# A change to a kernel

A Trainium2 kernel in raw Bass. Each change is traced through the code before it is run; then its result is given, and at the end why.

## The inputs

From the reference program:

~~~python
D_MODEL = 1024
BATCH = 1
SEQ = 1024
DEPTH = 2
DEC_BATCH = 8
DEC_SEQ = 8
PAST_LEN = 256
PAGE_SIZE = 128
N_A = DEPTH // 2
N_B = DEPTH - N_A
RET_HEADS = 8
RET_DK = D_MODEL // RET_HEADS
RET_DV = 2 * RET_DK
RET_QK_W = RET_HEADS * RET_DK
RET_V_W = RET_HEADS * RET_DV
RET_IN_W = 2 * RET_QK_W + 2 * RET_V_W
RET_CHUNK = 128
ROPE_BASE = 10000.0
SB_HEADS = 16
SB_DH = D_MODEL // SB_HEADS
SB_W = SB_HEADS * SB_DH
SB_IN_W = 2 * SB_W
SB_QBLOCK = 128
SB_BIAS_INIT = -6.0
EPS = 1e-6
kernel_name = "yoco_retention_stickbreaking_step"
F32 = jnp.float32
_drawn_inputs = setup_inputs
def setup_inputs(seed: int = 0) -> dict:
    key = jax.random.key(seed)
    ks = jax.random.split(key, 24)
    n_pages = PAST_LEN // PAGE_SIZE
    n_used = DEC_BATCH * n_pages
    n_pool = n_used + max(n_used // 4, 1)
    nrm = jax.random.normal
    page_table = jax.random.permutation(ks[0], n_pool)[:n_used].reshape(DEC_BATCH, n_pages).astype(jnp.int32)
    return {
        "x_prompt": nrm(ks[1], (BATCH, SEQ, D_MODEL), F32),
        "x_sample": nrm(ks[2], (DEC_BATCH, DEC_SEQ, D_MODEL), F32),
        "state_ret": 0.1 * nrm(ks[3], (N_A, DEC_BATCH, RET_HEADS, RET_DK, RET_DV), F32),
        "cache_k": nrm(ks[4], (n_pool, PAGE_SIZE, SB_HEADS, SB_DH), F32),
        "cache_v": nrm(ks[5], (n_pool, PAGE_SIZE, SB_HEADS, SB_DH), F32),
        "page_table": page_table,
        "c_prompt": nrm(ks[6], (BATCH, D_MODEL), F32),
        "c_sample": nrm(ks[7], (DEC_BATCH, D_MODEL), F32),
        "ada_w": nrm(ks[8], (DEPTH, D_MODEL, 3 * D_MODEL), F32) * D_MODEL ** -0.5,
        "ada_b": 0.01 * nrm(ks[9], (DEPTH, 3 * D_MODEL), F32),
        "norm_g": 1.0 + 0.05 * nrm(ks[10], (DEPTH, D_MODEL), F32),
        "ret_w_in": nrm(ks[11], (N_A, D_MODEL, RET_IN_W), F32) * D_MODEL ** -0.5,
        "ret_norm_g": 1.0 + 0.05 * nrm(ks[12], (N_A, RET_V_W), F32),
        "ret_w_out": nrm(ks[13], (N_A, RET_V_W, D_MODEL), F32) * RET_V_W ** -0.5,
        "kv_norm_g": 1.0 + 0.05 * nrm(ks[14], (D_MODEL,), F32),
        "w_kv": nrm(ks[15], (D_MODEL, 2 * SB_W), F32) * D_MODEL ** -0.5,
        "sb_q_g": 1.0 + 0.05 * nrm(ks[16], (N_B, SB_DH), F32),
        "sb_k_g": 1.0 + 0.05 * nrm(ks[17], (SB_DH,), F32),
        "sb_w_in": nrm(ks[18], (N_B, D_MODEL, SB_IN_W), F32) * D_MODEL ** -0.5,
        "sb_w_out": nrm(ks[19], (N_B, SB_W, D_MODEL), F32) * SB_W ** -0.5,
        "sb_bias": SB_BIAS_INIT + 0.5 * nrm(ks[20], (N_B, SB_HEADS), F32),
    }
def setup_inputs(seed=0):
    import zlib
    import numpy as np
    out = dict(_drawn_inputs(seed))
    spreads = {}
    factors = {'ret_norm_g': 2.675, 'sb_q_g': 42.999, 'sb_bias': 5.026}
    for name, (base, spread) in spreads.items():
        noise = np.random.default_rng([zlib.crc32(name.encode()), seed]).standard_normal(out[name].shape)
        drawn = base * np.exp(spread * noise) if base else spread * noise
        out[name] = __import__('jax').numpy.asarray(drawn.astype(out[name].dtype))
    for name, factor in factors.items():
        out[name] = (out[name] * factor).astype(out[name].dtype)
    return out
~~~

## The kernel

This version passes the check below. Parts that the changes do not touch are left out, as marked.

~~~python
import math
from contextlib import ExitStack
import concourse.bass as bass
from concourse import mybir
from concourse.alu_op_type import AluOpType as ALU
ACT = mybir.ActivationFunctionType
AX = mybir.AxisListType
F32 = mybir.dt.float32
F32R = mybir.dt.float32r
I32 = mybir.dt.int32
P = 128
D = 1024
KD = D // P
SEQ = 1024
NPT = SEQ // P
NT = NPT + 1
DB, DS = 8, 8
NS = DB * DS
# ... lines 19 to 22 left out
H = 8
DK, DV = 128, 256
AH = 16
DH = 64
NB = 512
EPS = 1e-6
FAR = -2.0 ** 30
def semaphores(nc, ctx, prefix):
    made = []
    def sem(name):
        made.append(nc.alloc_semaphore(f"{prefix}_{name}"))
        return made[-1]
# ... lines 35 to 39 left out
def rows(t):
    return P if t < NPT else NS
class Count:
    def __init__(self):
        self.base, self.n, self.turn, self.per = 0, 0, None, 0
# ... lines 45 to 52 left out
        self.base, self.n, self.turn, self.per = self.base + self.n, 0, turn, per
    def leave(self, turns):
        assert self.n == self.per, (self.n, self.per)
        self.base, self.n, self.turn = self.base + turns * self.per, 0, None
def build_program(nc, t_in, t_out):
    ctx = ExitStack()
    with ctx:
        persist = Persistent(nc, ctx, t_in)
        with ExitStack() as layer:
            h = Modulated(nc, layer)
            head = HeadWeights(nc, layer)
            opening(nc, t_in, persist, h, head)
            first = FirstWeights(nc, "ro", t_in["ret_w_out"][0], H * DV // P)
# ... lines 66 to 74 stand in the diff
        output(nc, t_in, t_out, persist, first, x)
class Persistent:
    def __init__(self, nc, ctx, t_in):
        def sb(name, shape, dt=F32):
            return ctx.enter_context(nc.sbuf_tensor(name, shape, dt))
        self.ident = sb("ident", [P, P])
        self.gain = sb("gain", [P, 3, KD, NC])
        self.shift = sb("shift", [P, 3, KD, NC])
# ... lines 83 to 88 left out
        self.eps = sb("eps", [P, 1])
        self.retained = nc.dram_tensor("retained", (H * DV, NT * P), F32, kind="Internal").ap()
        self.q_rows = nc.dram_tensor("q_rows", (NT * P, D), F32, kind="Internal").ap()
        self.g_cols = nc.dram_tensor("g_cols", (D, NT * P), F32, kind="Internal").ap()
        self.x_mid = nc.dram_tensor("x_mid", (NT * P, D), F32, kind="Internal").ap()
        self.attended = nc.dram_tensor("attended", (D, NT * P), F32, kind="Internal").ap()
class Modulated:
    def __init__(self, nc, ctx):
        self.hi = ctx.enter_context(nc.sbuf_tensor("rt_h_hi", [P, KD, SEQ + 2 * NS], F32R))
        self.lo, self.raw = overlaid(nc, ctx, "rt_h_lo", "rt_h_raw", [P, KD, SEQ])
        self.raw_s = ctx.enter_context(nc.sbuf_tensor("rt_h_raw_s", [P, KD, NS], F32))
# ... lines 100 to 104 left out
        self.at = at = at_top(nc, 2 * KD * (QKV + DV) * 4)
# ... lines 106 to 109 left out
        self.w_hi = nc.alloc_sbuf_tensor_at("rt_w_hi", [P, KD, QKV], F32R, offset=at)
        self.w_lo = nc.alloc_sbuf_tensor_at("rt_w_lo", [P, KD, QKV], F32R, offset=at + KD * QKV * 4)
        self.w_raw = nc.alloc_sbuf_tensor_at("rt_w_raw", [P, KD, QKV], F32, offset=at + KD * QKV * 4)
# ... lines 113 to 117 left out
def opening(nc, t_in, ps, h, head):
    ctx = ExitStack()
    with ctx:
        def sb(name, shape, dt=F32):
            return ctx.enter_context(nc.sbuf_tensor(f"op_{name}", shape, dt))
        sem = semaphores(nc, ctx, "op")
        CGS = 4
        GW = 32
        AR, XR = 4, 4
# ... lines 127 to 132 left out
        bias = sb("bias", [P, NB])
        mod = sb("mod", [P, NB])
        ada = sb("ada", [P, AR, SP_COLS])
        squares = sb("squares", [P, D])
        small = sb("small", [P, 3, NT])
        ss, root, rstd = small[:, 0], small[:, 1], small[:, 2]
        xn = sb("xn", [P, 2, D])
        x_ring = sb("x_ring", [P, XR, D])
        assert nc.sbuf_base <= head.at + 2 * KD * DV * 4
        def bank(name, n=1):
            return ctx.enter_context(nc.psum_tensor(f"op_{name}", [P, n, NB], F32))
        tr, acc, tr_c, tr_v, tr_m = bank("tr", 4), bank("acc"), bank("tr_c"), bank("tr_v"), bank("tr_m")
# ... lines 145 to 149 left out
        squared, rooted, inverted, scaled, turned, taken = (sem("squared"), sem("rooted"), sem("inverted"), sem("scaled"),
                                                            sem("turned"), sem("taken"))
        ada_used, added, mod_turned = sem("ada_used"), sem("added"), sem("mod_turned")
# ... lines 153 to 208 left out
            def turn(t):
                r = rows(t)
                pe.wait_ge(scaled, t + 1)
                if t >= 2:
                    pe.wait_ge(taken, 2 * (t - 1))
                for k in range(KD):
                    dst = tr[:, 2 * (t % 2) + k // 4, (k % 4) * P:(k % 4) * P + r]
                    last = nc.tensor.transpose(dst, xn[0:r, t % 2, k * P:(k + 1) * P], ps.ident[0:r, 0:r])
                last.then_inc(turned, 1)
# ... lines 218 to 235 left out
        def _(dve):
# ... lines 237 to 244 left out
            def scale(t):
# ... lines 246 to 252 left out
            def take(t):
                r = rows(t)
                dve.wait_ge(turned, t + 1)
# ... lines 256 to 274 left out
            nc.vector.tensor_tensor(mod[:], acc[:, 0, :], bias[:], ALU.add).then_inc(added, 1)
            dve.wait_ge(mod_turned, 1)
            m = tr_m[:, 0, :].rearrange("p (k c r) -> p c k r", k=4, c=CGS)[:, :, :, 0:NC]
            def by_half(buf):
                return buf.rearrange("p (c k) r -> p c k r", c=2)
            nc.vector.tensor_copy(by_half(ps.shift[:, 0]), m[:, 0:2])
# ... lines 281 to 318 stand in the diff
            for k in range(KD):
# ... lines 320 to 327 stand in the diff
            if t < NPT:
                for k in range(KD):
                    last = nc.vector.tensor_scalar(full[:, q % 2, k, :], tr(q)[:, k, :], ps.gain[:, sets[n], k, 0:1],
                                                   ps.shift[:, sets[n], k, 0:1], ALU.mult, ALU.add)
                last.then_inc(full_ready, 1)
            else:
                each = [P, KD, DB, DS]
                cols = full[:, q % 2, :, 0:NS].rearrange("p k (b i) -> p k b i", b=DB)
                nc.vector.tensor_tensor(cols, tr(q)[:, :, 0:NS].rearrange("p k (b i) -> p k b i", b=DB),
                                        ps.gain[:, sets[n], :, 1:NC].unsqueeze(3).to_broadcast(each),
                                        ALU.mult).then_inc(sample_scaled, 1)
# ... lines 339 to 355 stand in the diff
        if before is not None:
            before(k)
        if t < NPT:
            cols = slice(t * P, (t + 1) * P)
            nc.tensor.matmul(dst, h_hi[:, k, cols], w_hi[:, k, :], start=k == 0, stop=False)
            nc.tensor.matmul(dst, h_hi[:, k, cols], w_lo[:, k, :], start=False, stop=False)
            last = nc.tensor.matmul(dst, h_lo[:, k, cols], w_hi[:, k, :], start=False, stop=k == KD - 1)
        else:
            nc.tensor.matmul(dst, h_hi[:, k, SEQ:SEQ + 2 * NS], w_hi[:, k, :], start=k == 0, stop=False)
            last = nc.tensor.matmul(dst, h_hi[:, k, SEQ:SEQ + 2 * NS], w_lo[:, k, :], start=False, stop=k == KD - 1)
    return last
SLOTS = NT + 3
def retention_heads(nc, t_in, t_out, ps, h_in, w_of, first):
    ctx = ExitStack()
    with ctx:
        def sb(name, shape, dt=F32):
            return ctx.enter_context(nc.sbuf_tensor(f"rt_{name}", shape, dt))
        sem = semaphores(nc, ctx, "rt")
        h_hi, h_lo, h_raw, h_raw_s = h_in.hi, h_in.lo, h_in.raw, h_in.raw_s
        R = 3
# ... lines 376 to 382 left out
        raw = sb("raw", [P, R, 2, DK])
# ... lines 384 to 394 left out
        GATES = 5
# ... lines 396 to 403 left out
        squares = sb("squares", [P, DV])
        ss = sb("ss", [P, NT])
        root = sb("root", [P, NT])
        rstd = sb("rstd", [P, NT])
        g_hi, g_lo, g_raw = w_of.g_hi, w_of.g_lo, w_of.g_raw
        w_hi, w_lo, w_raw = w_of.w_hi, w_of.w_lo, w_of.w_raw
        assert nc.sbuf_base <= w_of.at
        def bank(name, n=1):
            return ctx.enter_context(nc.psum_tensor(f"rt_{name}", [P, n, NB], F32))
        acc, acc_g = bank("acc", 2), bank("acc_g", 2)
        tr, sc, out, st = bank("tr"), bank("sc"), bank("out"), bank("st")
        consts = sem("consts")
        g_loaded, old_loaded = sem("g_loaded"), sem("old_loaded")
        w_hi_s, w_lo_s, g_hi_s, g_lo_s = sem("w_hi"), sem("w_lo"), sem("g_hi"), sem("g_lo")
        projected, projected_g = sem("projected"), sem("projected_g")
        taken, taken_g, rotated, turned = sem("taken"), sem("taken_g"), sem("rotated"), sem("turned")
        turned_out, scored, masked, attended = sem("turned_out"), sem("scored"), sem("masked"), sem("attended")
        o_taken, state_ready, new_ready = sem("o_taken"), sem("state_ready"), sem("new_ready")
        rooted, inverted, gated, stored, cleared = sem("rooted"), sem("inverted"), sem("gated"), sem("stored"), sem("cleared")
# ... lines 423 to 426 left out
        h_full, h_hi_s, h_lo_s = sem("h_full"), sem("h_hi"), sem("h_lo")
# ... lines 428 to 509 left out
            def turn(h, t):
                pe.wait_ge(rotated, after(h, t))
                pe.wait_ge(turned_out, freed(h, t, 1))
                if t == 0:
                    pe.wait_ge(o_out, h * TURNS + 1)
                for n in range(2):
                    last = nc.tensor.transpose(tr[:, 0, n * P:(n + 1) * P], rot[:, t % R, n, :], ps.ident[:])
                last.then_inc(turned, 1)
# ... lines 518 to 585 left out
                    def before(k, t=t):
                        if t == 0 and k % 2 == 0:
                            pe.wait_ge(w_lo_s, h * 4 + (k // 2 + 1))
                        if t < NPT and t % 2 == 0:
                            pe.wait_ge(h_lo_s, (t // 2) * KD + k + 1)
# ... lines 591 to 891 left out
    def __init__(self, u, hh, c0, n, first, last, b=None):
        self.u, self.hh, self.c0, self.n, self.first, self.last, self.b = u, hh, c0, n, first, last, b
# ... lines 894 to 901 left out
        def sb(name, shape, dt=F32):
            nonlocal at
            made = nc.alloc_sbuf_tensor_at(f"sa_{name}", shape, dt, offset=at)
            at += -(-4 * math.prod(shape[1:]) // 32) * 32
            return made
# ... lines 907 to 914 left out
        self.bias = sb("bias", [P, 2])
# ... lines 916 to 928 left out
def attention(nc, t_in, t_out, ps, proj, first):
    ctx = ExitStack()
    with ctx:
        def sb(name, shape, dt=F32):
            return ctx.enter_context(nc.sbuf_tensor(f"pa_{name}", shape, dt))
        sem = semaphores(nc, ctx, "pa")
# ... lines 935 to 967 left out
        bias = sb("bias", [P, 2, AH])
# ... lines 969 to 983 left out
        def bank(name, n=1):
            return ctx.enter_context(nc.psum_tensor(f"pa_{name}", [P, n, NB], F32))
        z, wt, acc, kq, out = bank("z", 2), bank("wt", 2), bank("acc"), bank("kq"), bank("out", 2)
# ... lines 987 to 1439 left out
        def _(dve):
# ... lines 1441 to 1527 left out
            def finish_gates(t):
# ... lines 1529 to 1539 left out
                nc.vector.tensor_tensor(own, src, own, ALU.mult).then_inc(g_ready, 1)
# ... lines 1541 to 1559 left out
                    own_heads(sample_before(p, 4))
                if sample_before(p, 6) is not None:
                    gate_sample(sample_before(p, 6))
# ... lines 1563 to 1569 stand in the diff
            return ctx.enter_context(nc.sbuf_tensor(f"ro_{name}", shape, dt))
# ... lines 1571 to 1577 stand in the diff
        AR = 4
        w_hi = sb("w_hi", [P, SLOTS_W, NB], F32R)
        second_lo, second_raw = overlaid(nc, ctx, "ro_w_lo1", "ro_w_raw1", [P, KT, NB])
        w_lo, w_raw = [first.lo, second_lo], [first.raw, second_raw]
        a_hi = sb("a_hi", [P, 2, KT, P], F32R)
        a_lo, a_raw = overlaid(nc, ctx, "ro_a_lo", "ro_a_raw", [P, 2, KT, P])
        selector = sb("selector", [NC, P + NS])
# ... lines 1585 to 1590 stand in the diff
        a_loaded = [sem("a_loaded0"), sem("a_loaded1")]
        x_loaded, w_loaded, selector_loaded = [sem("x_loaded0"), sem("x_loaded1")], [sem("w_loaded0"), sem("w_loaded1")], sem("selector_loaded")
# ... lines 1593 to 1600 stand in the diff
        @block.sync
        def _(sp):
            def load_a(s):
# ... lines 1604 to 1606 left out
                sp.dma_start(a_raw[:, s % 2, :, 0:rows(t)], retained[:, :, t * P:t * P + rows(t)]).then_inc(a_loaded[s % 2], 16)
# ... lines 1608 to 1615 left out
            for s in range(2, len(steps)):
                load_a(s)
                if s == 3:
                    for q in range(2):
                        part = slice(KH * q, KH * (q + 1))
                        src = first.w.rearrange("(k p) n -> p k n", p=P)[:, part, NB:2 * NB]
# ... lines 1622 to 1627 stand in the diff
                rows_of = (slice(0, P), slice(P, P + NS))[part]
                if part:
                    pe.wait_ge(gate_taken, 2)
                else:
                    pe.wait_ge(selector_loaded, 16)
# ... lines 1633 to 1642 stand in the diff
                    if k % KH == 0:
                        pe.wait_ge(a_lo_s, HALVES * s + k // KH + 1)
                    hi, lo = w_hi[:, slot(n, k), :], w_lo[n][:, k, :]
                    nc.tensor.matmul(dst, a_hi[:, s % 2, k, :], hi, start=k == 0, stop=False)
                    last = nc.tensor.matmul(dst, a_hi[:, s % 2, k, :], lo, start=False, stop=t == NPT and k == KT - 1)
                    if t < NPT:
                        last = nc.tensor.matmul(dst, a_lo[:, s % 2, k, :], hi, start=False, stop=k == KT - 1)
# ... lines 1650 to 1657 stand in the diff
                nc.scalar.copy(a_hi[:, s % 2, ks, 0:r], a_raw[:, s % 2, ks, 0:r]).then_inc(a_hi_s, 1)
            def split_w(n, k):
                if n:
                    act.wait_ge(w_loaded[k // KH], 16)
                nc.scalar.activation(w_hi[:, slot(n, k), :], w_raw[n][:, k, :], ACT.Copy, scale=ps.ret_g[:, k:k + 1]).then_inc(hi_s, 1)
# ... lines 1663 to 1670 left out
            for s, (n, t) in enumerate(steps):
# ... lines 1672 to 1674 left out
                if s == 0:
                    act.wait_ge(gate_spread, 2)
                    nc.scalar.copy(gate_p[:], spread[:].rearrange("p a b -> p (a b)")).then_inc(gate_taken, 2)
                if s == 1:
                    act.wait_ge(gate_spread, 4)
                    nc.scalar.copy(gate_s[:], spread[0:NS].rearrange("p a b -> p (a b)")).then_inc(gate_taken, 1)
                if n == 0 and t == NPT - 2:
                    for k in range(AHEAD):
                        split_w(1, k)
                if n == 0 and t == NPT:
# ... lines 1685 to 1690 stand in the diff
                r, ks = rows(steps[s][1]), slice(KH * q, KH * (q + 1))
                dve.wait_ge(a_hi_s, HALVES * s + q + 1)
                hi, raw = a_hi[:, s % 2, ks, 0:r], a_raw[:, s % 2, ks, 0:r]
                dst = a_lo[:, s % 2, ks, :] if r == P else a_hi[:, s % 2, ks, NS:P]
                nc.vector.tensor_tensor(dst, raw, hi.bitcast(F32), ALU.subtract).then_inc(a_lo_s, 1)
            def rest_w(n, k):
# ... lines 1697 to 1708 stand in the diff
                    dve.wait_ge(x_loaded[n], 32)
                if t < NPT:
                    xs = x[:, t, cols]
                    nc.vector.tensor_tensor(scaled[:, s % 2, :], acc[:, s % AR, :], gate_p[:, cols], ALU.mult).then_inc(scaled_s, 1)
                    dve.wait_ge(scaled_s, s + 1)
                    nc.vector.tensor_tensor(xs, xs, scaled[:, s % 2, :], ALU.add).then_inc(added, 1)
                    return
                xs = x[0:NS, t, cols]
                dve.wait_ge(added, s)
                dve.wait_ge(gate_taken, 3)
# ... lines 1719 to 1722 left out
                nc.vector.tensor_tensor(xs, xs, scaled[0:NS, 0, :], ALU.add).then_inc(half_added, 1)
                dve.wait_ge(half_added, n + 1)
                nc.vector.tensor_tensor(xs, xs, scaled[0:NS, 1, :], ALU.add).then_inc(added, 1)
# ... lines 1726 to 1733 left out
            for s, (n, t) in enumerate(steps):
# ... lines 1735 to 1739 left out
                if n == 0 and t == NPT - 2:
                    for k in range(AHEAD):
                        rest_w(1, k)
# ... lines 1743 to 1750 stand in the diff
            return ctx.enter_context(nc.sbuf_tensor(f"kq_{name}", shape, dt))
        sem = semaphores(nc, ctx, "kq")
        def out_rows(name):
            return (t_out[name + "_prompt"][0].rearrange("s h d -> s (h d)"),
# ... lines 1755 to 1761 stand in the diff
        ss = sb("ss", [P, 2, HC])
        root = sb("root", [P, 2, HC])
        rstd = sb("rstd", [P, 2, HC])
# ... lines 1765 to 1771 stand in the diff
        hi_s, lo_s, made = sem("w_hi_s"), sem("w_lo_s"), sem("made")
        taken, squared, summed, rooted, normed, ready = (sem("taken"), sem("squared"), sem("summed"), sem("rooted"),
                                                         sem("normed"), sem("ready"))
# ... lines 1775 to 1779 left out
        w_kv, w_qg = t_in["w_kv"], t_in["sb_w_in"][0]
# ... lines 1781 to 1784 left out
        SWITCH, GATES = 4, 6
        steps = [(c, t) for c in range(len(chunks) - 1) for t in range(NT)]
        SPLITS = 4
        KS = KD // SPLITS
        LEAD = 4
        def normed_before(s):
            return len([1 for c, t in steps[:s] if chunks[c][2] is not None])
        def last_use(s):
            return 16 * (s // 2)
# ... lines 1794 to 1804 stand in the diff
                found.append((1, s - (SWITCH - 1) * NT))
            return found
# ... lines 1807 to 1809 left out
        xn_flat = xn[:].rearrange("p a b -> p (a b)")
        full_flat = full[:].rearrange("p a k c -> p (a k c)")
# ... lines 1812 to 1820 stand in the diff
        @block.sync
        def _(sp):
# ... lines 1823 to 1825 left out
                k, c0 = j % KD, (j // KD) * CG * NB
                sp.dma_start(ada_tile(j), t_in["ada_w"][1][k * P:(k + 1) * P, c0:c0 + CG * NB]).then_inc(ada_loaded[j % 2], 16)
# ... lines 1828 to 1838 stand in the diff
                    for j in range(2, KD + 2):
                        load_ada(j)
                elif c == 3:
# ... lines 1842 to 1844 left out
                    sp.dma_start(full_flat[0:NC, 0:2 * D], t_in["ada_b"][1:2, 0:2 * D].to_broadcast([NC, 2 * D])).then_inc(bias_loaded, 16)
            sp.wait_ge(x_stored, 32)
            sp.wait_ge(taken, len(steps))
            to = ps.g_cols[0:NB, SEQ:SEQ + NS].rearrange("(d p) c -> p d c", p=P)
            src = out[:, (len(steps) - 1) % 2, 0:4 * NS].rearrange("p (d c) -> p d c", d=4)
            sp.dma_start(to, src).then_inc(last_stored, 16)
# ... lines 1851 to 1867 stand in the diff
                else:
                    for d in range(4):
# ... lines 1870 to 1883 left out
                if s == ADA_ADD + 2:
                    pe.wait_ge(mod_added, 1)
                    for k in range(2 * KD):
                        last = nc.tensor.transpose(tr[:, 2, k * NC:(k + 1) * NC], xn_flat[0:NC, k * P:(k + 1) * P], ps.ident[0:NC, 0:NC])
                    last.then_inc(mod_turned, 1)
# ... lines 1889 to 1902 stand in the diff
                r = rows(t)
                act.wait_ge(made, s + 1)
                if chunks[c][2] is not None:
                    m = normed_before(s)
                    if m >= 2:
                        act.wait_ge(normed, m - 1)
                        act.wait_ge(summed, m - 1)
                    if t < NPT:
                        nc.scalar.activation(squares[:, m % 2, :], acc[:, s % 4, :], ACT.Square).then_inc(squared, 1)
                        nc.scalar.copy(y[:, m % 2, :], acc[:, s % 4, :]).then_inc(taken, 1)
                    else:
                        act.wait_ge(merged, c + 1)
                        nc.scalar.activation(squares[0:r, m % 2, :], y[0:r, m % 2, :], ACT.Square).then_inc(squared, 1)
                        act.sem_inc(taken, 1)
                    act.wait_ge(summed, m + 1)
                    nc.scalar.activation(root[0:r, m % 2, :], ss[0:r, m % 2, :], ACT.Sqrt, scale=1.0 / DH,
                                         bias=ps.eps[0:r]).then_inc(rooted, 1)
# ... lines 1920 to 1931 left out
                if 3 <= t < 3 + SPLITS and c + 1 < len(chunks):
                    split(c + 1, t - 3)
# ... lines 1934 to 1949 stand in the diff
                    rest_slot(dve, n, i)
                r = rows(t)
                if t == NPT:
                    dve.wait_ge(made, s + 1)
                    if chunks[c][2] is not None:
                        dve.wait_ge(normed, normed_before(s) - 1)
# ... lines 1956 to 1966 left out
                    nc.vector.tensor_tensor(dst, dst, two, ALU.add).then_inc(merged, 1)
                if chunks[c][2] is not None:
# ... lines 1969 to 1971 left out
                    dve.wait_ge(squared, m + 1)
                    nc.vector.tensor_reduce(ss[0:r, m % 2, :], heads(squares, m), AX.X, ALU.add).then_inc(summed, 1)
                    dve.wait_ge(rooted, m + 1)
                    nc.vector.reciprocal(rstd[0:r, m % 2, :], root[0:r, m % 2, :]).then_inc(own, 1)
# ... lines 1976 to 2006 left out
        def _(pool):
# ... lines 2008 to 2022 left out
            for n in range(2):
                pool.wait_ge(stored[n], 16 * len([s for s in range(len(steps) - 1) if s % 2 == n]))
# ... lines 2025 to 2027 left out
def at_top(nc, size):
    assert nc.sbuf_base <= nc.sbuf_top - size
    return nc.sbuf_top - size
def input_rows(t_in, t):
    return t_in["x_prompt"][0, t * P:(t + 1) * P, :] if t < NPT else t_in["x_sample"].rearrange("b i d -> (b i) d")
class FirstWeights:
    def __init__(self, nc, tag, w_rows, KT):
        self.w, self.KT = w_rows, KT
        at = at_top(nc, KT * NB * 4)
        self.lo = nc.alloc_sbuf_tensor_at(f"{tag}_w_lo0", [P, KT, NB], F32R, offset=at)
        self.raw = nc.alloc_sbuf_tensor_at(f"{tag}_w_raw0", [P, KT, NB], F32, offset=at)
    def load(self, sp, loaded):
        sp.dma_start(self.raw[:], self.w.rearrange("(k p) n -> p k n", p=P)[:, :, 0:NB]).then_inc(loaded, 16)
        sp.wait_ge(loaded, 16)
def overlaid(nc, ctx, name, raw_name, shape):
    at = nc.sbuf_base
# ... lines 2044 to 2051 stand in the diff
            self.w_hi.append(nc.alloc_sbuf_tensor_at(f"kq_w_hi{n}", [P, KD, NB], F32R, offset=at))
            at += KD * NB * 4
            self.w_lo.append(nc.alloc_sbuf_tensor_at(f"kq_w_lo{n}", [P, KD, NB], F32R, offset=at))
            self.w_raw.append(nc.alloc_sbuf_tensor_at(f"kq_w_raw{n}", [P, KD, NB], F32, offset=at))
# ... lines 2056 to 2074 stand in the diff
    with ctx:
        def sb(name, shape, dt=F32):
            return ctx.enter_context(nc.sbuf_tensor(f"ao_{name}", shape, dt))
        sem = semaphores(nc, ctx, "ao")
        NH = D // NB
        SPLITS = 4
        KS = KD // SPLITS
        AR = 4
        w_hi = sb("w_hi", [P, NH, KD, NB], F32R)
        second_lo, second_raw = overlaid(nc, ctx, "ao_w_lo1", "ao_w_raw1", [P, KD, NB])
        w_lo, w_raw = [first.lo, second_lo], [first.raw, second_raw]
# ... lines 2086 to 2093 left out
        acc = ctx.enter_context(nc.psum_tensor("ao_acc", [P, AR, NB], F32))
        spread = ctx.enter_context(nc.psum_tensor("ao_spread", [P, 2, NB], F32))
        a_loaded = [sem(f"a_loaded{t}") for t in range(NT)]
        x_loaded, w_loaded, selector_loaded = [sem("x_loaded0"), sem("x_loaded1")], sem("w_loaded"), sem("selector_loaded")
        hi_s, lo_s, a_hi_s, a_lo_s = sem("w_hi_s"), sem("w_lo_s"), sem("a_hi_s"), sem("a_lo_s")
        gate_spread, gate_taken = sem("gate_spread"), sem("gate_taken")
        made, scaled_s, half_added, added, stored = sem("made"), sem("scaled_s"), sem("half_added"), sem("added"), sem("stored")
# ... lines 2101 to 2247 left out
    half = DK // 2
# ... lines 2249 to 2289 left out
OUTPUTS = {"y_prompt": (1, SEQ, D), "y_sample": (DB, DS, D), "st_prompt": (1, 1, H, DK, DV),
# ... lines 2291 to 2299 left out
    t_in = {name: nc.dram_tensor("in_" + name, a.shape, mybir.dt.from_np(a.dtype), kind="ExternalInput").ap()
            for name, a in arrays.items()}
    t_out = {name: nc.dram_tensor("out_" + name, shape, F32, kind="ExternalOutput").ap() for name, shape in OUTPUTS.items()}
# ... lines 2303 to 2305 left out
~~~

## The check

Each version is built for the chip and then run in the instruction-level simulator with its race detector on. The run must end, and the outputs must be finite and agree with the reference within bounds. A version can fail by a data race, a semaphore race, a deadlock, NaN or inf, wrong values, a read of memory that it has not written, or a refusal by the build. The simulator fills memory that was never written with NaN and refuses most reads of bytes that still belong to an earlier tile. The race detector takes semaphore waits and drains, with what follows from them, as order. Queue order serves between TensorE's matmuls and transposes, except in the row-tile case below; on another engine it does not order a compute instruction's write after an earlier compute instruction's read, whatever the distance. It also counts as data races, when nothing orders them, two engines on one PSUM bank and 32-partition quadrant, reads included; two matmuls from different row tiles of one tiling mode into one bank and quadrant; and two Pool instructions in which different Q7 cores both read or both write the same 16 partitions, the cores being counted from each operand's start partition. A wait on an engine's compute instruction covers its earlier compute instructions. Most reads of SBUF or PSUM bytes last written under another tensor's name are refused, padding included.

## Change 1, to the kernel above

~~~diff
--- before.py
+++ after.py
@@ -66,9 +66,10 @@
             retention_heads(nc, t_in, t_out, persist, h, head, first)
         with ExitStack() as middle:
             x = middle.enter_context(nc.sbuf_tensor("x", [P, NT, D], F32))
-            retained_out(nc, t_in, persist, first, x)
+            rated = middle.enter_context(nc.sbuf_tensor("rated", [P, 3, NT], F32))
             proj = Projection(nc)
-            shared_kv_and_queries(nc, t_in, t_out, persist, x, proj)
+            retained_out(nc, t_in, persist, first, x, rated, proj)
+            shared_kv_and_queries(nc, t_in, t_out, persist, x, rated, proj)
         first = FirstWeights(nc, "ao", t_in["sb_w_out"][0], KD)
         attention(nc, t_in, t_out, persist, proj, first)
         x = ctx.enter_context(nc.sbuf_tensor("x_out", [P, NT, D], F32))
@@ -281,38 +282,45 @@
             for c in range(2):
                 nc.vector.scalar_tensor_tensor(ps.gain[:, 0, 4 * c:4 * c + 4, :], m[:, 2 + c], 1.0,
                                                vec_t[:, 4 * c:4 * c + 4].unsqueeze(2).to_broadcast([P, 4, NC]), ALU.add, ALU.mult)
-def tile_preparation(nc, ps, sem, sets, x, xn, full, squares, small, tr, hi, lo, x_ready, xn_free, h_free):
+def tile_preparation(nc, ps, sem, sets, x, xn, full, squares, small, tr, proj, xn_free, h_free):
     ss, root, rstd = small[:, 0], small[:, 1], small[:, 2]
     squared, rooted, inverted, scaled = sem("x_squared"), sem("x_rooted"), sem("x_inverted"), sem("x_scaled")
     turned, sample_scaled, full_ready = sem("turned_x"), sem("sample_scaled"), sem("full_ready")
     h_hi_s, h_lo_s = sem("h_hi_s"), sem("h_lo_s")
+    EARLY = proj.EARLY
+    unrated = [t for t in range(NT) if t not in proj.RATED]
+    def order(n, t):
+        return n * NT + t - EARLY
+    def here(n, t):
+        return (0 if n else EARLY) <= t < NT
     def act_slot(act, n, s):
-        t, q = s - 1, n * NT + s - 1
-        if 0 <= t < NT:
-            act.wait_ge(inverted, t + 1)
+        t = s - 1
+        if here(n, t):
+            q = order(n, t)
+            if t in unrated:
+                act.wait_ge(inverted, unrated.index(t) + 1)
             xn_free(act, n, t)
             if q >= 2:
                 act.wait_ge(turned, q - 1)
             nc.scalar.activation(xn[0:rows(t), q % 2, :], x(t), ACT.Copy, scale=rstd[0:rows(t), t:t + 1]).then_inc(scaled, 1)
-        if n == 0 and s < NT:
-            r = rows(s)
-            x_ready(act, s)
-            if s:
-                act.wait_ge(squared, s)
+        if n == 0 and s in unrated:
+            r, done = rows(s), unrated.index(s)
+            if done:
+                act.wait_ge(squared, done)
             nc.scalar.activation(squares[0:r], x(s), ACT.Square, accum_out=ss[0:r, s:s + 1]).then_inc(squared, 1)
-            act.wait_ge(squared, s + 1)
+            act.wait_ge(squared, done + 1)
             nc.scalar.activation(root[0:r, s:s + 1], ss[0:r, s:s + 1], ACT.Sqrt, scale=1.0 / D,
                                  bias=ps.eps[0:r]).then_inc(rooted, 1)
-        t, q = s - 2, n * NT + s - 2
-        if 0 <= t < NT:
-            r = rows(t)
+        t = s - 2
+        if here(n, t):
+            q = order(n, t)
             act.wait_ge(full_ready, q + 1)
             h_free(act, n, t)
-            nc.scalar.copy(hi[:, :, t * P:t * P + r], full[:, q % 2, :, 0:r]).then_inc(h_hi_s, 1)
+            nc.scalar.copy(proj.hi(t), full[:, q % 2, :, 0:rows(t)]).then_inc(h_hi_s, 1)
     def pe_slot(pe, n, s):
-        t, q = s - 1, n * NT + s - 1
-        if 0 <= t < NT:
-            r = rows(t)
+        t = s - 1
+        if here(n, t):
+            r, q = rows(t), order(n, t)
             pe.wait_ge(scaled, q + 1)
             if q >= 2:
                 pe.wait_ge(full_ready, q - 1)
@@ -320,8 +328,9 @@
                 last = nc.tensor.transpose(tr(q)[:, k, 0:r], xn[0:r, q % 2, k * P:(k + 1) * P], ps.ident[0:r, 0:r])
             last.then_inc(turned, 1)
     def dve_slot(dve, n, s):
-        t, q = s - 2, n * NT + s - 2
-        if 0 <= t < NT:
+        t = s - 2
+        if here(n, t):
+            q = order(n, t)
             dve.wait_ge(turned, q + 1)
             if q >= 2:
                 dve.wait_ge(h_lo_s, q - 1)
@@ -339,17 +348,15 @@
                 dve.wait_ge(sample_scaled, n + 1)
                 nc.vector.tensor_tensor(cols, cols, ps.shift[:, sets[n], :, 1:NC].unsqueeze(3).to_broadcast(each),
                                         ALU.add).then_inc(full_ready, 1)
-        if n == 0 and s < NT:
-            dve.wait_ge(rooted, s + 1)
+        if n == 0 and s in unrated:
+            dve.wait_ge(rooted, unrated.index(s) + 1)
             nc.vector.reciprocal(rstd[0:rows(s), s:s + 1], root[0:rows(s), s:s + 1]).then_inc(inverted, 1)
     def rest_slot(engine, n, s):
-        t, q = s - 3, n * NT + s - 3
-        if 0 <= t < NT:
-            cols = slice(t * P, t * P + rows(t))
+        t = s - 3
+        if here(n, t):
+            q = order(n, t)
             engine.wait_ge(h_hi_s, q + 1)
-            dst = lo[:, :, cols] if t < NPT else hi[:, :, SEQ + NS:]
-            engine.tensor_tensor(dst, full[:, q % 2, :, 0:rows(t)], hi[:, :, cols].bitcast(F32),
-                                    ALU.subtract).then_inc(h_lo_s, 1)
+            engine.tensor_tensor(proj.lo(t), full[:, q % 2, :, 0:rows(t)], proj.hi(t).bitcast(F32), ALU.subtract).then_inc(h_lo_s, 1)
     return act_slot, pe_slot, dve_slot, rest_slot, scaled, h_lo_s
 def product(nc, dst, h_hi, h_lo, w_hi, w_lo, t, before=None):
     for k in range(KD):
@@ -1563,7 +1570,7 @@
             weigh(NPC - 1)
             for p in range(NPC - 4, NPC):
                 gate_at(p)
-def retained_out(nc, t_in, ps, first, x):
+def retained_out(nc, t_in, ps, first, x, rated, proj):
     ctx = ExitStack()
     with ctx:
         def sb(name, shape, dt=F32):
@@ -1571,7 +1578,7 @@
         sem = semaphores(nc, ctx, "ro")
         KT = first.KT
         NH = D // NB
-        AHEAD = 8
+        AHEAD = 4
         SLOTS_W = KT + AHEAD
         HALVES = 2
         KH = KT // HALVES
@@ -1585,6 +1592,8 @@
         gate_p = sb("gate_p", [P, D])
         gate_s = sb("gate_s", [NS, D])
         scaled = sb("scaled", [P, 2, NB])
+        xn = sb("xn", [P, D])
+        full = sb("full", [P, KD, P])
         assert nc.sbuf_base <= nc.sbuf_top - KT * NB * 4
         acc = ctx.enter_context(nc.psum_tensor("ro_acc", [P, AR, NB], F32))
         spread = ctx.enter_context(nc.psum_tensor("ro_spread", [P, 2, NB], F32))
@@ -1593,8 +1602,15 @@
         hi_s, lo_s, a_hi_s, a_lo_s = sem("w_hi_s"), sem("w_lo_s"), sem("a_hi_s"), sem("a_lo_s")
         gate_spread, gate_taken = sem("gate_spread"), sem("gate_taken")
         made, scaled_s, half_added, added = sem("made"), sem("scaled_s"), sem("half_added"), sem("added")
+        kq_loaded, squared, rooted, inverted = sem("kq_loaded"), sem("squared"), sem("rooted"), sem("inverted")
+        normed, turned, full_ready, h_hi_s, h_lo_s = sem("normed"), sem("turned"), sem("full_ready"), sem("h_hi_s"), sem("h_lo_s")
         block = ctx.enter_context(nc.Block(no_gpsimd_drain=True))
-        steps = [(n, t) for n in range(NH) for t in range(NT)]
+        SECOND = [0, 1, 2, 3, 4, 5, NPT, 6, 7]
+        steps = [(0, t) for t in range(NT)] + [(1, t) for t in SECOND]
+        EARLY = proj.EARLY
+        norm_at = {2 + 2 * t: t for t in range(EARLY)}
+        ss, root, rstd = rated[:, 0], rated[:, 1], rated[:, 2]
+        turned_x = spread[:].rearrange("p a (k c) -> p (a k) c", c=P)
         retained = ps.retained.rearrange("(k p) c -> p k c", p=P)
         def slot(n, k):
             return (n * KT + k) % SLOTS_W
@@ -1622,6 +1638,9 @@
                         sp.dma_start(w_raw[1][:, part, :], src).then_inc(w_loaded[q], 16)
                 if s == 4:
                     load_x(1)
+                if s == NT + 2:
+                    sp.dma_start(proj.first_raw[:], t_in["w_kv"].rearrange("(k p) n -> p k n", p=P)[:, :, 2 * NB:3 * NB]).then_inc(kq_loaded, 16)
+            sp.wait_ge(kq_loaded, 16)
         @block.tensor
         def _(pe):
             def spread_gate(part):
@@ -1633,10 +1652,19 @@
                 for n in range(NH):
                     nc.tensor.matmul(spread[0:(P, NS)[part], n, :], selector[:, rows_of], ps.gate[:, 0, n * NB:(n + 1) * NB],
                                      start=True, stop=True).then_inc(gate_spread, 1)
+            def turn(t):
+                pe.wait_ge(normed, t + 1)
+                if t == 0:
+                    pe.wait_ge(gate_taken, 3)
+                else:
+                    pe.wait_ge(full_ready, t)
+                for k in range(KD):
+                    last = nc.tensor.transpose(turned_x[:, k, :], xn[:, k * P:(k + 1) * P], ps.ident[:])
+                last.then_inc(turned, 1)
             for s, (n, t) in enumerate(steps):
                 if s >= AR:
                     pe.wait_ge(added, s - AR + 1)
-                dst, r = acc[:, s % AR, :], P
+                dst = acc[:, s % AR, :]
                 for k in range(KT):
                     if t == 0:
                         pe.wait_ge(lo_s, n * KT + k + 1)
@@ -1650,8 +1678,27 @@
                 last.then_inc(made, 1)
                 if s < 2:
                     spread_gate(s)
+                if s - NT in norm_at:
+                    turn(norm_at[s - NT])
         @block.scalar
         def _(act):
+            def rate(i):
+                t, r = SECOND[i], rows(SECOND[i])
+                act.wait_ge(added, NT + i + 1)
+                if i:
+                    act.wait_ge(squared, i)
+                earlier = len([at for at in norm_at if at < i + 2])
+                if earlier:
+                    act.wait_ge(turned, earlier)
+                nc.scalar.activation(xn[0:r], x[0:r, t, :], ACT.Square, accum_out=ss[0:r, t:t + 1]).then_inc(squared, 1)
+                act.wait_ge(squared, i + 1)
+                nc.scalar.activation(root[0:r, t:t + 1], ss[0:r, t:t + 1], ACT.Sqrt, scale=1.0 / D, bias=ps.eps[0:r]).then_inc(rooted, 1)
+            def norm(t):
+                act.wait_ge(inverted, t + 1)
+                nc.scalar.activation(xn[:], x[:, t, :], ACT.Copy, scale=rstd[:, t:t + 1]).then_inc(normed, 1)
+            def split_h(t):
+                act.wait_ge(full_ready, t + 1)
+                nc.scalar.copy(proj.hi(t), full[:]).then_inc(h_hi_s, 1)
             def split_a(s, q):
                 r, ks = rows(steps[s][1]), slice(KH * q, KH * (q + 1))
                 act.wait_ge(a_loaded[s % 2], 16 * (s // 2 + 1))
@@ -1685,6 +1732,13 @@
                     act.wait_ge(made, NT)
                     for k in range(AHEAD, KT):
                         split_w(1, k)
+                i = s - NT
+                if i - 1 in norm_at:
+                    split_h(norm_at[i - 1])
+                if 0 <= i - 2 < len(proj.RATED):
+                    rate(i - 2)
+                if i in norm_at:
+                    norm(norm_at[i])
         @block.vector
         def _(dve):
             def rest_a(s, q):
@@ -1697,12 +1751,27 @@
                 dve.wait_ge(hi_s, n * KT + k + 1)
                 nc.vector.scalar_tensor_tensor(w_lo[n][:, k, :], w_raw[n][:, k, :], ps.ret_g[:, k:k + 1],
                                                w_hi[:, slot(n, k), :].bitcast(F32), ALU.mult, ALU.subtract).then_inc(lo_s, 1)
+            def invert(i):
+                t, r = SECOND[i], rows(SECOND[i])
+                dve.wait_ge(rooted, i + 1)
+                nc.vector.reciprocal(rstd[0:r, t:t + 1], root[0:r, t:t + 1]).then_inc(inverted, 1)
+            def fill(t):
+                dve.wait_ge(turned, t + 1)
+                if t:
+                    dve.wait_ge(h_lo_s, t)
+                for k in range(KD):
+                    last = nc.vector.tensor_scalar(full[:, k, :], turned_x[:, k, :], ps.gain[:, 1, k, 0:1], ps.shift[:, 1, k, 0:1],
+                                                   ALU.mult, ALU.add)
+                last.then_inc(full_ready, 1)
+            def rest_h(t):
+                dve.wait_ge(h_hi_s, t + 1)
+                nc.vector.tensor_tensor(proj.lo(t), full[:], proj.hi(t).bitcast(F32), ALU.subtract).then_inc(h_lo_s, 1)
             def add(s):
                 n, t = steps[s]
                 cols = slice(n * NB, (n + 1) * NB)
                 dve.wait_ge(made, s + 1)
                 if s >= 2:
-                    dve.wait_ge(added, s - 1 if t else s)
+                    dve.wait_ge(added, s if steps[s - 1][1] == NPT else s - 1)
                 if s == 0:
                     dve.wait_ge(gate_taken, 2)
                 if t == 0:
@@ -1743,8 +1812,15 @@
                 if n == 0 and t == NPT:
                     for k in range(AHEAD, KT):
                         rest_w(1, k)
+                i = s - NT
+                if i - 2 in norm_at:
+                    rest_h(norm_at[i - 2])
+                if i - 1 in norm_at:
+                    fill(norm_at[i - 1])
+                if 0 <= i - 2 < len(proj.RATED):
+                    invert(i - 2)
             add(len(steps) - 1)
-def shared_kv_and_queries(nc, t_in, t_out, ps, x, proj):
+def shared_kv_and_queries(nc, t_in, t_out, ps, x, rated, proj):
     ctx = ExitStack()
     with ctx:
         def sb(name, shape, dt=F32):
@@ -1755,7 +1831,7 @@
                     t_out[name + "_sample"].rearrange("b i h d -> (b i) (h d)"))
         def scratch(ap):
             return ap[0:SEQ, :], ap[SEQ:SEQ + NS, :]
-        h_hi, h_lo, w_hi, w_lo, w_raw = proj.h_hi, proj.h_lo, proj.w_hi, proj.w_lo, proj.w_raw
+        w_hi, w_lo, w_raw = proj.w_hi, proj.w_lo, proj.w_raw
         HC = NB // DH
         y = sb("y", [P, 2, NB])
         squares = sb("squares", [P, 2, NB])
@@ -1765,7 +1841,6 @@
         out = sb("out", [P, 2, NB])
         xn = sb("xn", [P, 2, D])
         full = sb("full", [P, 2, KD, P])
-        small = sb("small", [P, 3, NT])
         acc = ctx.enter_context(nc.psum_tensor("kq_acc", [P, 4, NB], F32))
         tr = ctx.enter_context(nc.psum_tensor("kq_tr", [P, 4, NB], F32))
         w_loaded = [sem("w_loaded0"), sem("w_loaded1")]
@@ -1794,11 +1869,13 @@
         def h_free(act, n, t):
             if n == 1:
                 act.wait_ge(made, (SWITCH - 1) * NT + t + 1)
+            elif t < 4:
+                act.wait_ge(lo_s, SPLITS)
         def xn_free(act, n, t):
             if n == 1:
                 act.wait_ge(mod_turned, 1)
         def slots_at(s):
-            found = []
+            found = [(0, i) for i in range(LEAD)] if s == 0 else []
             if s + LEAD < SLOTS:
                 found.append((0, s + LEAD))
             if (SWITCH - 1) * NT <= s < (SWITCH - 1) * NT + SLOTS:
@@ -1812,9 +1889,8 @@
         def ada_tile(j):
             return (xn_flat, full_flat)[j % 2][:, 0:CG * NB]
         act_slot, pe_slot, dve_slot, rest_slot, _, h_ready = tile_preparation(
-            nc, ps, sem, [1, 2], lambda t: x[0:rows(t), t, :], xn, full, squares[:].rearrange("p a b -> p (a b)"), small,
-            lambda q: tr[:, 2 * (q % 2):2 * (q % 2) + 2, :].rearrange("p a (k c) -> p (a k) c", c=P), h_hi, h_lo,
-            lambda act, t: None, xn_free, h_free)
+            nc, ps, sem, [1, 2], lambda t: x[0:rows(t), t, :], xn, full, squares[:].rearrange("p a b -> p (a b)"), rated,
+            lambda q: tr[:, 2 * (q % 2):2 * (q % 2) + 2, :].rearrange("p a (k c) -> p (a k) c", c=P), proj, xn_free, h_free)
         x_stored, last_stored = sem("x_stored"), sem("last_stored")
         assert nc.sbuf_base <= proj.at
         block = ctx.enter_context(nc.Block(no_gpsimd_drain=True))
@@ -1828,11 +1904,12 @@
             for c, (w, n, _, _, _) in enumerate(chunks):
                 if c >= 2:
                     sp.wait_ge(made, (c - 1) * NT)
-                sp.dma_start(w_raw[c % 2][:], w.rearrange("(k p) n -> p k n", p=P)[:, :, n * NB:(n + 1) * NB]).then_inc(w_loaded[c % 2], 16)
+                if c:
+                    sp.dma_start(w_raw[c % 2][:], w.rearrange("(k p) n -> p k n", p=P)[:, :, n * NB:(n + 1) * NB]).then_inc(w_loaded[c % 2], 16)
                 if c == 1:
                     sp.dma_start(ps.x_mid[0:SEQ, :].rearrange("(t p) d -> p t d", p=P), x[:, 0:NPT, :]).then_inc(x_stored, 16)
                     sp.dma_start(ps.x_mid[SEQ:SEQ + NS, :], x[0:NS, NPT, :]).then_inc(x_stored, 16)
-                    sp.wait_ge(h_ready, NT)
+                    sp.wait_ge(h_ready, NT - proj.EARLY)
                     load_ada(0)
                     load_ada(1)
                 elif c == 2:
@@ -1851,17 +1928,18 @@
             sp.wait_ge(last_stored, 16)
         @block.tensor
         def _(pe):
-            for i in range(LEAD):
-                pe_slot(pe, 0, i)
             for s, (c, t) in enumerate(steps):
-                if t == 0:
+                def before(k, c=c, t=t):
+                    if t == 0 and k % KS == 0:
+                        pe.wait_ge(lo_s, SPLITS * c + k // KS + 1)
+                if c == GATES and t == 0:
                     pe.wait_ge(lo_s, SPLITS * (c + 1))
-                if c in (0, SWITCH):
-                    pe.wait_ge(h_ready, (c // SWITCH) * NT + t + 1)
+                if c == SWITCH or c == 0 and t >= proj.EARLY:
+                    pe.wait_ge(h_ready, (c // SWITCH) * NT + t + 1 - proj.EARLY)
                 if s >= 4:
                     pe.wait_ge(taken, s - 3)
                 if c != GATES:
-                    last = product(nc, acc[:, s % 4, :], h_hi, h_lo, w_hi[c % 2], w_lo[c % 2], t)
+                    last = tile_product(nc, acc[:, s % 4, :], proj, c % 2, t, before)
                 elif t < NPT:
                     for k in range(KD):
                         last = gate_product(nc, acc[:, s % 4, :], proj, c % 2, t, k)
@@ -1889,14 +1967,13 @@
         @block.scalar
         def _(act):
             def split(c, q):
-                act.wait_ge(w_loaded[c % 2], 16 * (c // 2 + 1))
+                raw = w_raw[c % 2] if c else proj.first_raw
+                if c:
+                    act.wait_ge(w_loaded[c % 2], 16 * (c // 2 + c % 2))
                 part = slice(KS * q, KS * (q + 1))
-                nc.scalar.copy(w_hi[c % 2][:, part, :], w_raw[c % 2][:, part, :]).then_inc(hi_s, 1)
-            for i in range(LEAD):
-                act_slot(act, 0, i)
-                if i >= 2:
-                    split(0, 2 * i - 4)
-                    split(0, 2 * i - 3)
+                nc.scalar.copy(w_hi[c % 2][:, part, :], raw[:, part, :]).then_inc(hi_s, 1)
+            for q in range(SPLITS):
+                split(0, q)
             for s, (c, t) in enumerate(steps):
                 for n, i in slots_at(s):
                     act_slot(act, n, i)
@@ -1934,16 +2011,13 @@
         @block.vector
         def _(dve):
             def split(c, q):
+                raw = w_raw[c % 2] if c else proj.first_raw
                 dve.wait_ge(hi_s, SPLITS * c + q + 1)
                 part = slice(KS * q, KS * (q + 1))
-                nc.vector.tensor_tensor(w_lo[c % 2][:, part, :], w_raw[c % 2][:, part, :], w_hi[c % 2][:, part, :].bitcast(F32),
+                nc.vector.tensor_tensor(w_lo[c % 2][:, part, :], raw[:, part, :], w_hi[c % 2][:, part, :].bitcast(F32),
                                         ALU.subtract).then_inc(lo_s, 1)
-            for i in range(LEAD):
-                dve_slot(dve, 0, i)
-                rest_slot(dve, 0, i)
-                if i >= 2:
-                    split(0, 2 * i - 4)
-                    split(0, 2 * i - 3)
+            for q in range(SPLITS):
+                split(0, q)
             for s, (c, t) in enumerate(steps):
                 for n, i in slots_at(s):
                     dve_slot(dve, n, i)
@@ -2044,8 +2118,10 @@
     lo = ctx.enter_context(nc.sbuf_tensor(name, shape, F32R))
     return lo, nc.alloc_sbuf_tensor_at(raw_name, shape, F32, offset=at)
 class Projection:
+    EARLY = 2
+    RATED = (0, 1, 2, 3, 4, 5, NPT)
     def __init__(self, nc):
-        at = at_top(nc, (SEQ + 2 * NS) * KD * 4 + SEQ * KD * 4 + 4 * KD * NB * 4)
+        at = at_top(nc, 2 * NS * KD * 4 + 2 * SEQ * KD * 4 + 4 * KD * NB * 4)
         self.at = at
         self.w_hi, self.w_lo, self.w_raw = [], [], []
         for n in range(2):
@@ -2056,19 +2132,36 @@
             at += KD * NB * 4
             if n == 0:
                 self.kept = at
-        self.h_hi = nc.alloc_sbuf_tensor_at("kq_h_hi", [P, KD, SEQ + 2 * NS], F32R, offset=at)
-        at += (SEQ + 2 * NS) * KD * 4
-        self.h_lo = nc.alloc_sbuf_tensor_at("kq_h_lo", [P, KD, SEQ], F32R, offset=at)
+        self.h_s = nc.alloc_sbuf_tensor_at("kq_h_s", [P, KD, 2 * NS], F32R, offset=at)
+        at += 2 * NS * KD * 4
+        self.h = nc.alloc_sbuf_tensor_at("kq_h", [P, NPT, 2, KD, P], F32R, offset=at)
+        self.first_raw = nc.alloc_sbuf_tensor_at("kq_first_raw", [P, KD, NB], F32, offset=at + 6 * 2 * KD * P * 4)
+    def hi(self, t):
+        return self.h[:, (t + 4) % NPT, 0] if t < NPT else self.h_s[:, :, 0:NS]
+    def lo(self, t):
+        return self.h[:, (t + 4) % NPT, 1] if t < NPT else self.h_s[:, :, NS:2 * NS]
+    def half(self, n, part, k):
+        return self.h[:, 4 * (1 - n):4 * (2 - n), part, k, :]
 def gate_product(nc, dst, proj, n, t, k):
-    rows, cols = slice(t // 2 * P, (t // 2 + 1) * P), slice(t % 2 * NB, (t % 2 + 1) * NB)
-    nc.tensor.matmul(dst, proj.w_hi[n][:, k, rows], proj.h_hi[:, k, cols], start=k == 0, stop=False)
-    nc.tensor.matmul(dst, proj.w_lo[n][:, k, rows], proj.h_hi[:, k, cols], start=False, stop=False)
-    return nc.tensor.matmul(dst, proj.w_hi[n][:, k, rows], proj.h_lo[:, k, cols], start=False, stop=k == KD - 1)
+    rows = slice(t // 2 * P, (t // 2 + 1) * P)
+    dst = dst.rearrange("p (t c) -> p t c", t=4)
+    nc.tensor.matmul(dst, proj.w_hi[n][:, k, rows], proj.half(t % 2, 0, k), start=k == 0, stop=False)
+    nc.tensor.matmul(dst, proj.w_lo[n][:, k, rows], proj.half(t % 2, 0, k), start=False, stop=False)
+    return nc.tensor.matmul(dst, proj.w_hi[n][:, k, rows], proj.half(t % 2, 1, k), start=False, stop=k == KD - 1)
+def tile_product(nc, dst, proj, n, t, before):
+    for k in range(KD):
+        before(k)
+        hi = proj.hi(t)[:, k, :] if t < NPT else proj.h_s[:, k, :]
+        nc.tensor.matmul(dst, hi, proj.w_hi[n][:, k, :], start=k == 0, stop=False)
+        last = nc.tensor.matmul(dst, hi, proj.w_lo[n][:, k, :], start=False, stop=t == NPT and k == KD - 1)
+        if t < NPT:
+            last = nc.tensor.matmul(dst, proj.lo(t)[:, k, :], proj.w_hi[n][:, k, :], start=False, stop=k == KD - 1)
+    return last
 def gate_product_sample(nc, dst, proj, n, d, ks):
     rows = slice(d * P, (d + 1) * P)
     for k in ks:
-        nc.tensor.matmul(dst[:, d * P:(d + 1) * P], proj.w_hi[n][:, k, rows], proj.h_hi[:, k, SEQ:SEQ + 2 * NS], start=k == 0, stop=False)
-        last = nc.tensor.matmul(dst[:, d * P:d * P + NS], proj.w_lo[n][:, k, rows], proj.h_hi[:, k, SEQ:SEQ + NS], start=False, stop=k == KD - 1)
+        nc.tensor.matmul(dst[:, d * P:(d + 1) * P], proj.w_hi[n][:, k, rows], proj.h_s[:, k, :], start=k == 0, stop=False)
+        last = nc.tensor.matmul(dst[:, d * P:d * P + NS], proj.w_lo[n][:, k, rows], proj.h_s[:, k, 0:NS], start=False, stop=k == KD - 1)
     return last
 def output(nc, t_in, t_out, ps, first, x):
     ctx = ExitStack()
~~~

### Trace

1. The hunks in order.
- build_program: adds `rated` [P,3,NT]; creates `Projection` before `retained_out`.
- tile_preparation: skips tiles 0 and 1 in round 0, skips statistics for `RATED`, writes through `proj.hi/lo`.
- retained_out: AHEAD 8→4, new `xn` and `full`, nine semaphores, step order SECOND, transposes into `spread`, DMA into `first_raw`, and rate/norm/split_h, invert/fill/rest_h.
- shared_kv_and_queries: chunk 0 weights come from `first_raw`, the lead-in loops become slots at s=0, h_ready and w_loaded counts move.
- Projection: `h_s`, `h` [P,8,2,KD,P], `first_raw`; gate products re-indexed; `tile_product` added.

2. Does the memory fit? Projection was 36864+32768+65536 = 135168 bytes; now it is 4096+65536+65536 = 135168. In retained_out w_hi loses 4 slots × 2048 = 8192 while xn and full add 4096 each, so growth is `rated` alone, 108 bytes plus padding. The printed ro tensors with x come to about 164.7 KB, plus 32768 on top: about 197.5 KB. The second kernel's printed tensors, x and 135168 come to about 201.0 KB and already fitted; there `small` leaves as `rated` arrives. The second kernel is the tighter one, so the ro total fits.

3. Does Projection trample the live "ro" weights? `first.lo` holds the top 16·512·4 = 32768 bytes, exactly slots 4–7 of `h` at 8192 bytes each. `(t + 4) % NPT` sends tile 0 to slot 4, tile 1 to 5, tiles 2 and 3 to 6 and 7; `first_raw` starts at slot 6. The ro scratch ends below that region by its assert. Tile 0 is written by split_h(0), behind full_ready, behind turned, and turn(0) follows the matmuls of s=11. All reads of `first.lo` (s≤8) are earlier on PE, and a wait on an engine's compute instruction covers its earlier compute instructions.

4. The `first_raw` DMA at s=11 follows load_a(11). That function's wait is left out, but it refills a_raw/a_lo slot 1, which step 9's matmuls read, so the passing code must hold it behind step 9. The n=0 reads end at step 8, so they are covered.

5. w_hi ring: slot(1,k)=(16+k)%20. k=0..3 gives 16..19, unused by n=0; k=4..15 gives 0..11, split only after `act.wait_ge(made, NT)`. No live slot is overwritten.

6. SECOND puts the sample at s=15. `scaled` has two slots, and the sample uses both. `s if steps[s - 1][1] == NPT else s - 1` gives 9 at s=9, 16 at s=16 and 16 at s=17. Slots 0 and 1 are therefore free before reuse. The sample's own `dve.wait_ge(added, s)` and half_added n+1 = 2 still match.

7. Does ro's `xn`, shared by rate and norm, race? The keys are {2:0, 4:1}. ACT at i=2: rate(0) waits added 10 and squared 1, then norm(0) waits inverted 1. At i=3: split_h(0), then rate(1) with earlier=1 waits turned 1, so PE has read xn. At i=4: rate(2), squared 3, then norm(1). At i=5: rate(3) has earlier=2 and waits turned 2. Each overwrite has a wait between.

8. Deadlock around s=11..13? PE finishes step 11, then waits normed 1. That needs rate(0) on added 10, made by add(9), and invert(0), which DVE issues at s=11. ACT at s=12 waits full_ready 1; DVE's fill(0) at s=12 waits turned 1. rest_h(0) at i=4 waits h_hi_s 1 from ACT i=3. fill(1) at i=5 waits turned 2 and h_lo_s 1. rest_h(1) is at i=6, and the last rate/invert, index 6, at i=8 (s=17) on added 16. Every producer precedes in its queue.

9. PSUM `spread`: turn(0) waits gate_taken 3, so both ACT reads are over; turn(1) waits full_ready 1, so DVE has read. The merged view is 8 × 128 fp32 over two banks, one transpose per 512-byte piece. fill takes one PSUM tensor input with SBUF pointer scalars, legal for VectorE by the Trainium skill's PSUM page. `full` is rewritten only after h_lo_s 1, which includes ACT's read. Gain set 1's writer is left out; the old second kernel read it from its first slots.

10. Second kernel, round 0. order(0,2)=0 through order(0,8)=6, order(1,0)=7; parity matches the old 2→8 and 9, so the `tr` banks beside the mod transpose in bank 2 stay put. Unrated tiles 6 and 7 use indices 0 and 1 for squared, rooted and inverted. Tiles 0–5 and 8 have rstd from indices 0..6 of SECOND, finished before the block ended.

11. s=0 runs slots 0..4. PE does tile 0's product after lo_s 1..4, from splits that ACT and DVE issue before their loops; then slots 3 and 4 transpose tiles 2 and 3. ACT's slot 4 waits full_ready 1, then lo_s 4 before writing slot 6. That covers DVE's reads of `first_raw`, and ACT's own through hi_s; DVE's write of lo(2) waits h_hi_s 1. PE at t=2 waits h_ready 1, made by slot 5 at s=1. At SWITCH the count is 8+t, equal to q+1. SP waits 7 = NT−EARLY before ada loads reuse xn and full.

12. Weight counts: c=1→16, c=2→16, c=3→32, c=4→32, matching loads that skip c=0. Is `2 * NB:3 * NB` chunk 0's slice? The list is left out. The old code filled `squares` during chunk 0's steps, which fits an unnormed value chunk in columns 1024–1535.

13. `half(0)` is slots 4–7, tiles 0–3; `half(1)` is slots 0–3, tiles 4–7. The destination becomes [P,4,128], 512 columns in one bank. The sample's [hi|lo] columns in `h_s` match the old ones. The "ao" weights later cover slots 6–7, where h_lo's upper k lay, used by every prompt gate, so the old protection must already stand behind all of them. Attention's other uses of proj are left out.

14. No fault stands in the printed lines. The riskiest access is writing tiles 2 and 3 over `first_raw`, closed by `act.wait_ge(lo_s, SPLITS)`. Left-out chunk order and attention uses leave modest doubt; the forecast is a pass.

Verdict before the run: it passes the check (chance of passing: 84 in 100).

### Result

The version passed the check. It also gave the right result on a Trainium2 chip.

## Why change 1 passed

A near version deadlocked:

~~~text
DeadlockException: Deadlock detected!
simulate(): machine quiescent with 51 timeline(s) still parked — deadlock:
  core 0 I-3592: parked on SemWait { wait: SyncWait { sync_type: semaphore, id: 113, ant_name: Some("ro_made"), wait_mode: sem_ge_imm, wait_value: Some(16), wait_reg: None }, receive_overhead_ns: 0 }
  core 0 I-4401: parked on SemWait { wait: SyncWait { sync_type: semaphore, id: 110, ant_name: Some("ro_a_lo_s"), wait_mode: sem_ge_imm, wait_value: Some(31), wait_reg: None }, receive_overhead_ns: 29 }
~~~

From that version to this one:

~~~diff
--- before.py
+++ after.py
@@ -1609,4 +1609,5 @@
         steps = [(0, t) for t in range(NT)] + [(1, t) for t in SECOND]
         EARLY = proj.EARLY
+        norm_at = {2 + 2 * t: t for t in range(EARLY)}
         ss, root, rstd = rated[:, 0], rated[:, 1], rated[:, 2]
         turned_x = spread[:].rearrange("p a (k c) -> p (a k) c", c=P)
@@ -1678,6 +1679,6 @@
                 if s < 2:
                     spread_gate(s)
-                if 0 <= s - NT - 3 < EARLY:
-                    turn(s - NT - 3)
+                if s - NT in norm_at:
+                    turn(norm_at[s - NT])
         @block.scalar
         def _(act):
@@ -1687,6 +1688,7 @@
                 if i:
                     act.wait_ge(squared, i)
-                if 0 < i <= EARLY:
-                    act.wait_ge(turned, i)
+                earlier = len([at for at in norm_at if at < i + 2])
+                if earlier:
+                    act.wait_ge(turned, earlier)
                 nc.scalar.activation(xn[0:r], x[0:r, t, :], ACT.Square, accum_out=ss[0:r, t:t + 1]).then_inc(squared, 1)
                 act.wait_ge(squared, i + 1)
@@ -1732,10 +1734,10 @@
                         split_w(1, k)
                 i = s - NT
-                if 0 <= i - 4 < EARLY:
-                    split_h(i - 4)
+                if i - 1 in norm_at:
+                    split_h(norm_at[i - 1])
                 if 0 <= i - 2 < len(proj.RATED):
                     rate(i - 2)
-                if 0 <= i - 2 < EARLY:
-                    norm(i - 2)
+                if i in norm_at:
+                    norm(norm_at[i])
         @block.vector
         def _(dve):
@@ -1812,10 +1814,10 @@
                         rest_w(1, k)
                 i = s - NT
-                if 0 <= i - 5 < EARLY:
-                    rest_h(i - 5)
+                if i - 2 in norm_at:
+                    rest_h(norm_at[i - 2])
+                if i - 1 in norm_at:
+                    fill(norm_at[i - 1])
                 if 0 <= i - 2 < len(proj.RATED):
                     invert(i - 2)
-                if 0 <= i - 3 < EARLY:
-                    fill(i - 3)
             add(len(steps) - 1)
 def shared_kv_and_queries(nc, t_in, t_out, ps, x, rated, proj):
~~~

The weakest place is DVE's queue in `retained_out`. One `full` buffer serves both early tiles, so `fill(1)` holds `dve.wait_ge(h_lo_s, t)` with t = 1, and the only source of that count is `rest_h(0)` on the same queue. DVE issues in order, so `rest_h(0)` must come first.

With `norm_at` = {2: 0, 4: 1}, `if i - 2 in norm_at:` issues `rest_h(0)` at i = 4 (s = 13), and `if i - 1 in norm_at:` issues `fill(1)` at i = 5 (s = 14).

The near version used `fill(i - 3)` and `rest_h(i - 5)`: `fill(1)` fell at i = 4 and `rest_h(0)` at i = 5. DVE therefore waited for its own later instruction, on every schedule. The printed message does not name that wait; the code does.

The message fits. `ro_a_lo_s` at 31 is PE's wait for step 15's first half (2·15 + 1). Thirty halves, steps 0 to 14, had been made, so DVE likely stopped in s = 13 after preparing step 14. The wait on `ro_made` 16 needs step 15 to finish; likely it is the refill for step 17, whose line is left out.

The deciding rule comes from the code's waits and in-order issue. The near version on a chip: not run.

The trace in hindsight. Step 8 decided it: "rest_h(0) at i=4" before "fill(1) at i=5" is the order the near version lacked, though the step did not single out DVE waiting on itself. Step 14 instead named the write over `first_raw` as the riskiest access.

Steps 4, 9, 12 and 13 rested on left-out lines: the wait in `load_a`, the writer of gain set 1, the chunk list, and attention's use of `proj`. Step 12's chunk slice was partly a guess. The simulator pass settles these doubts for the check, and the chip's right result supports the values there.

To carry over. When a software pipeline through a single buffer is rescheduled, list each engine's slots by trip and check that the stage releasing the buffer is issued before the next fill that waits for it, above all when both sit on one queue.
